# A change to a kernel

A Trainium2 kernel in raw Bass. Each change is traced through the code before it is run; then its result is given, and at the end why.

## The inputs

From the reference program:

~~~python
D_MODEL = 2048
BATCH = 1
SEQ = 256
DEPTH = 1
DILATED_GROUPS = ((128, 1), (512, 4), (2048, 16))
N_ATTN_GROUPS = len(DILATED_GROUPS)
HEADS_PER_GROUP = 4
HEAD_DIM = 128
N_ATTN_HEADS = N_ATTN_GROUPS * HEADS_PER_GROUP
QKV_W = N_ATTN_HEADS * HEAD_DIM
ATTN_OUT = HEADS_PER_GROUP * HEAD_DIM
REL_BUCKETS = 32
REL_MAX_DIST = 2048
D_INNER = 2 * D_MODEL
SSM_HEAD_DIM = 64
SSM_HEADS = D_INNER // SSM_HEAD_DIM
SSM_GROUPS = 8
HEADS_PER_SSM_GROUP = SSM_HEADS // SSM_GROUPS
D_STATE = 128
CONV_K = 4
CHUNK = 128
CONV_DIM = D_INNER + 2 * SSM_GROUPS * D_STATE
D_FF = ((8 * D_MODEL // 3 + 255) // 256) * 256
SPLITS = (QKV_W, QKV_W, QKV_W, D_INNER, CONV_DIM, SSM_HEADS, D_MODEL, D_MODEL)
N_IN = sum(SPLITS)
EPS = 1e-6
BRANCH_WIDTH = D_MODEL // 2
N_BRANCH = 3
PLE_DIM = 256
NORM_EPS = 1e-6
LRU_BLOCK = 64
LRU_BLOCKS = BRANCH_WIDTH // LRU_BLOCK
CONV_WIDTH = 4
LRU_C = 8.0
NSA_HEADS = BRANCH_WIDTH // HEAD_DIM
NSA_KV_HEADS = 2
CMP_BLOCK = 32
CMP_STRIDE = 16
def setup_inputs(seed=0):
    out = dict(first_inputs(seed))
    for name, value in second_inputs(seed + 1).items():
        if name != "x":
            out[name + "_2"] = value
    return out
def setup_inputs(seed=0):
    import zlib
    import numpy as np
    out = dict(_drawn_inputs(seed))
    spreads = {}
    factors = {'b_mod': 3.621,
     'conv_b': 8.0,
     'd_skip': 4.404,
     'ssm_norm_w': 3.161,
     'conv_b_2': 2.744,
     'lru_ba_2': 52.161,
     'lru_bx_2': 22.084,
     'cmp_pos_2': 8.0,
     'nsa_q_gain_2': 8.0,
     'nsa_k_gain_2': 8.0,
     'fox_q_gain_2': 8.0,
     'fox_k_gain_2': 8.0}
    for name, (base, spread) in spreads.items():
        noise = np.random.default_rng([zlib.crc32(name.encode()), seed]).standard_normal(out[name].shape)
        drawn = base * np.exp(spread * noise) if base else spread * noise
        out[name] = jnp.asarray(drawn.astype(out[name].dtype))
    for name, factor in factors.items():
        out[name] = (out[name] * factor).astype(out[name].dtype)
    return out
~~~

## The kernel

This version passes the check below. Parts that the changes do not touch are left out, as marked.

~~~python
from contextlib import ExitStack
import numpy as np
import concourse.bass as bass
from concourse import mybir
F32 = mybir.dt.float32
F32R = mybir.dt.float32r
ALU = mybir.AluOpType
ACT = mybir.ActivationFunctionType
AX = mybir.AxisListType
P = 128
S = 256
D = 2048
DT = D // P
# ... lines 14 to 19 left out
PHASES = [
    ("qkv", 36, 36), ("dt", 1, 1), ("gs", 16, 16),
# ... lines 22 to 30 stand in the diff
_c = _e = 0
for _n, _k, _r in PHASES:
    C0[_n], E0[_n] = _c, _e
    _c, _e = _c + _k, _e + _r
CHUNKS = _c
KFO = 11
# ... lines 37 to 46 left out
for _n, _k in CST:
# ... lines 48 to 56 left out
def first_and_second_block(nc, w16, w11, wm, cst_d, onehot, xt, pt, wab, cw2, out):
    ctx = ExitStack()
    with ctx:
        BASE = 16512
        CSTB = BASE + 98304
        W = CSTB + 9216
        def sb(name, shape, offset, dt=F32):
            return nc.alloc_sbuf_tensor_at(name, shape, dt, offset=offset)
        def sem(name):
            return ctx.enter_context(nc.semaphore(name))
        raw = sb("raw", [P, 4, 16, P], BASE)
        wlo = sb("wlo", [P, 4, 16, P], BASE, F32R)
        whi = sb("whi", [P, 4, 16, P], BASE + 32768, F32R)
        act2 = sb("act2", [P, DT, 2, S], BASE + 65536, F32R)
        act_hi, act_lo = act2[:, :, 0, :], act2[:, :, 1, :]
# ... lines 72 to 87 left out
        rstd = sb("rstd", [P, S], CSTB + 8192)
        def C(name, a=0, n=1):
            return cst[:, CO[name] + a:CO[name] + a + n]
# ... lines 91 to 102 left out
        qkv = sb("qkv", [P, 36, S], W)
# ... lines 104 to 143 left out
        tf = sb("tf", [P, 4, S], W + 90112)
# ... lines 145 to 170 stand in the diff
        kp_lo = sb("kp_lo", [P, 2, 32, 30], R2 + 35840, F32R)
        cw2s = sb("cw2s", [P, 2, 2, P], R2 + 43520)
        hc = sb("hc", [P, 2, 2, 30], R2 + 45568)
        hct = sb("hct", [30, 2, 256], R2 + 20480)
# ... lines 175 to 182 stand in the diff
        fx = sb("fx", [P, 24, S], R2)
# ... lines 184 to 187 left out
        m2_hi, m2_lo = m2_2[:, :, 0, :], m2_2[:, :, 1, :]
# ... lines 189 to 192 left out
        accp = ctx.enter_context(nc.psum_tensor("accp", [P, 2, 512], F32))
# ... lines 194 to 199 stand in the diff
        raw_in = [sem(f"raw_in{i}") for i in range(4)]
        hi_done = sem("hi_done")
        lo_done = sem("lo_done")
        used = sem("used")
        evac = sem("evac")
        summed = sem("summed")
        shaped = sem("shaped")
# ... lines 207 to 212 left out
        quarter = sem("quarter")
        quarter_hi = sem("quarter_hi")
        quarter_lo = sem("quarter_lo")
# ... lines 216 to 220 left out
        rq, rm, rv, rs = sem("rms_squares"), sem("rms_sum"), sem("rms_recip"), sem("rms_root")
        acts_ok = sem("acts_ok")
# ... lines 223 to 237 left out
        y_mm, y_ev, sq_ok = sem("y_mm"), sem("y_ev"), sem("sq_ok")
# ... lines 239 to 245 stand in the diff
            "conv", "weights", "mm", "gates", "logs", "exps", "squares", "roots", "y"))
        lam_x = sem("lam")
        yb_ok = sem("yb_ok")
# ... lines 249 to 251 left out
        hn_ok = sem("head_normed")
# ... lines 253 to 259 stand in the diff
        YB = (3, 4, 0, 1)
        B2, _b = {}, 0
# ... lines 262 to 265 left out
        NSA_N = [0, 2, 4, 6, 12, 16]
# ... lines 267 to 282 stand in the diff
        MORDER = [0, 4, 1, 5, 2, 6, 3, 7] + list(range(8, 24))
        MSTAGES = [(0, 13, mraw_a, 4), (13, 16, mraw_b, 4), (16, 19, mraw_b, 4), (19, 20, mraw_w, 2), (20, 24, mraw_c, 2)]
        MACC = (macc, macp)
# ... lines 286 to 339 left out
        def _(pool):
            def lo_quarter(n, src):
                pool.wait_ge(quarter_hi, n + 1)
                t = slice(4 * (n % 4), 4 * (n % 4) + 4)
# ... lines 344 to 363 stand in the diff
                if wide:
                    both = x2.rearrange("p a n -> p (a n)")
                    if not last:
                        pe.matmul(acc, wh, both, start=first, stop=False, skip_group_check=True)
                    mm = pe.matmul(acc[:, 0:S], wl, x2[:, 0, :], start=False, stop=False, skip_group_check=True)
                    if last:
                        mm = pe.matmul(acc, wh, both, start=first, stop=True, skip_group_check=True)
                else:
                    pe.matmul(acc[:, 0:S], wh, x2[:, 0, :], start=first, stop=False)
                    pe.matmul(acc[:, 0:S], wh, x2[:, 1, :], start=False, stop=False)
                    mm = pe.matmul(acc[:, 0:S], wl, x2[:, 0, :], start=False, stop=last)
# ... lines 375 to 380 stand in the diff
# ... lines 381 to 393 left out
            def first_chunk(c, e, n):
                def rhs(k):
                    if k % 4 == 0:
                        pe.wait_ge(quarter_lo, 4 * n + k // 4 + 1)
                    return acts(k)
                chunk(c, e, rhs)
# ... lines 400 to 541 left out
            def late(rhs, k0, sm, n):
                def f(k):
                    if k == k0:
                        pe.wait_ge(sm, n)
                    return rhs(k)
                return f
# ... lines 548 to 590 left out
            def sixteen(ph, rhs=acts, first=None):
                def part(i):
                    for j in range(8):
                        chunk(C0[ph] + j + 8 * i, E0[ph] + j + 8 * i, first if first and i + j == 0 else rhs)
                part(0)
                for i in range(1, 2):
                    part(i)
            def halves(c, e, rhs, kts, ms=1):
                pe.wait_ge(lo_done, c + 1)
                for h in range(2):
                    n = 8 // kts // ms
                    for r in range(n):
                        eh = e + (h * n + r)
                        pe.wait_ge(*out_of(eh - 1))
                        for m in range(ms):
# ... lines 606 to 630 stand in the diff
# ... lines 631 to 634 left out
                for t in range(4):
                    for w in range(2):
                        mm = pe.matmul(pw[:, t, w * S:(w + 1) * S], wabs[:, t, w, :], uc[:, 4 * i + t, :], start=True, stop=True)
# ... lines 638 to 644 stand in the diff
# ... lines 645 to 648 left out
                src = hq_[:, n % 2, :] if cols == 512 else kcs[:, 0, :]
                pe.matmul(pw[:, 5, 0:cols], ones[:, :], src, start=True, stop=True).then_inc(hm, 1)
# ... lines 651 to 669 left out
            for j in range(8):
# ... lines 671 to 675 left out
                for h in range(2):
                    for k in range(4 * h, 4 * h + 4):
                        kk = 8 * (j % 4) + k
                        wh, wl = (w[:, c % 4, 2 * k:2 * k + 2, :].rearrange("p a n -> p (a n)") for w in (whi, wlo))
# ... lines 680 to 682 left out
                    mm.then_inc(used, 1)
            pe.wait_ge(*out_of(E0["cmp"] + 2))
# ... lines 685 to 691 stand in the diff
                pe.matmul(pw[:, 0, 0:30], cw2s[:, 0, m, :], hc[:, 0, m, :], start=m == 0, stop=m == 1)
            for x in range(2):
                for m in range(2):
# ... lines 695 to 701 stand in the diff
# ... lines 702 to 748 left out
            def attention(b0, b1, ph):
                att_logits(b0)
                for b in range(b0, b1):
# ... lines 752 to 767 stand in the diff
                if 2 <= c < 18 and c % 2 == 0:
                    head_sum(6 + c // 2)
# ... lines 770 to 780 stand in the diff
# ... lines 781 to 789 left out
        def _(act):
            def hi(c):
# ... lines 792 to 794 left out
                if c >= 4:
                    act.wait_ge(used, 2 * (c - 4) + 2)
                k = KFO if C0["fo"] <= c < C0["lx"] else 16
                act.activation(whi[:, c % 4, 0:k, :], raw[:, c % 4, 0:k, :], ACT.Copy).then_inc(hi_done, 1)
            def split_hi(c):
# ... lines 800 to 806 stand in the diff
# ... lines 807 to 809 left out
            act.activation(cact[:, :], C("c", 0, 16), ACT.Silu).then_inc(cact_ok, 1)
            act.wait_ge(x_in, 16)
            act.activation(sqT[:, :, :], xT[:, :, :], ACT.Square).then_inc(rq, 1)
# ... lines 813 to 932 left out
            def shape(e, buf, func, **kw):
                act.wait_ge(*out_of(e + 1))
                act.activation(buf, buf, func, **kw).then_inc(shaped, 1)
# ... lines 936 to 982 left out
            act.wait_ge(acts_ok, 4)
            act.wait_ge(used, 2 * C0["fo"])
            act.wait_ge(x1_st, 16)
            act.dma_start(x1r[:, :, :].rearrange("p k n -> p (k n)"), x1_d).then_inc(x1_in, 16)
            for i in range(0, 8):
                for m in range(2):
# ... lines 989 to 998 stand in the diff
                    for j in range(4):
                        c, e = C0[ph] + j + 4 * i, E0[ph] + j + 4 * i
# ... lines 1001 to 1012 stand in the diff
            for i in range(2):
                for j in range(4):
# ... lines 1015 to 1026 left out
                    if j == 0:
                        act.wait_ge(lru_mm, i + 1)
                        if not i:
                            act.dma_start(wabs[:, :, :, :], wab[:, 4:8]).then_inc(wab_in, 16)
                        for t in range(4):
# ... lines 1032 to 1039 stand in the diff
            split_hi(c + 2)
            act.wait_ge(spx, 2)
            act.activation(sft[32:40, 1, :], sft[32:40, 0, :], ACT.Exp, scale=-1.0).then_inc(spe, 1)
            act.wait_ge(*out_of(E0["bf"] + 1))
            act.activation(zf[0:24, :], zf[0:24, :], ACT.Sigmoid).then_inc(zf_ok, 1)
# ... lines 1045 to 1054 left out
            for c in range(20):
# ... lines 1056 to 1059 left out
                if c - 2 in NSA_N:
                    if c == 2:
                        act.wait_ge(gn_ok, 1)
                    act.wait_ge(*out_of(E0["nq"] + c))
# ... lines 1064 to 1066 left out
            for j in range(8):
                split_hi(C0["cmp"] + j + 1)
# ... lines 1069 to 1080 stand in the diff
                               pw[:, 2 + n % 2, :].rearrange("p (m t d) -> p m t d", m=2, t=2), ACT.Copy).then_inc(tp_ev, 1)
            act.wait_ge(kc_mm, 1)
            act.activation(kcT[:, :], pw[:, 0, 0:30], ACT.Copy)
            act.activation(kcs[:, 0, :], pw[:, 0, 0:30], ACT.Square).then_inc(hq, 1)
# ... lines 1085 to 1091 stand in the diff
                    kind, h0, q = BATCH[b]
                    n = P * (q + 1) if kind else 15
                    l = (lg3 if kind == 3 else lg2)[:, b % 2]
                    act.wait_ge(aA, 8 + b + 1)
                    for r in range(4):
# ... lines 1097 to 1104 stand in the diff
                    pt = (pT3 if kind == 3 else pT2)[:, b % 2].rearrange("p (r t) n -> p r t n", t=2)
                    rows, k = (P, q + 1) if kind else (15, 1)
# ... lines 1107 to 1117 stand in the diff
                if 3 <= c < 19 and c % 2:
                    head_root(7 + (c - 3) // 2, hr_[:, :], he_[:, :])
                if 2 <= c < 18 and c % 2 == 0:
                    act.wait_ge(*out_of(E0["fx"] + c))
                    head_squares(6 + c // 2, two(fx, c - 2))
                if c >= 19 and c % 2:
                    copy_out(8 + (c - 19) // 2, vn3[:, :, c - 19:c - 17, :])
# ... lines 1125 to 1134 stand in the diff
            for c in range(2):
                split_hi(C0["ple"] + c + 1)
                for h in range(2):
                    act.wait_ge(used, 2 * (C0["ple"] + c) + h + 1)
# ... lines 1139 to 1150 left out
        def _(dve):
# ... lines 1152 to 1158 left out
            def split_lo(c):
                lo(c + 1)
            def add(c, e, out):
                dve.wait_ge(used, 2 * c + 2)
                dve.tensor_reduce(out, accp[:, e % 2, :].rearrange("p (a n) -> p n a", a=2), AX.X, ALU.add).then_inc(summed, 1)
# ... lines 1164 to 1173 left out
            def pair(hi, lo, src):
                dve.tensor_copy(hi, src)
                dve.drain()
                return dve.tensor_tensor(lo, src, hi.bitcast(F32), ALU.subtract)
# ... lines 1178 to 1186 left out
            def newton(r, v, tmp):
                dve.tensor_tensor(tmp, r, r, ALU.mult)
                dve.drain()
                dve.tensor_tensor(tmp, tmp, v, ALU.mult)
                dve.drain()
                dve.tensor_scalar(tmp, tmp, -0.5, 1.5, ALU.mult, ALU.add)
                dve.drain()
                dve.tensor_tensor(r, r, tmp, ALU.mult)
                dve.drain()
# ... lines 1196 to 1262 left out
            def low_quarter(n, src):
                dve.wait_ge(quarter_hi, n + 1)
                t = slice(4 * (n % 4), 4 * (n % 4) + 4)
                dve.tensor_tensor(act_lo[:, t, :], src[:, t, :], act_hi[:, t, :].bitcast(F32), ALU.subtract).then_inc(quarter_lo, 1)
# ... lines 1267 to 1511 left out
            for i in range(0, 8):
                for m in range(2):
# ... lines 1514 to 1519 left out
                    fin = Cd("fin", i * 2 + m)
# ... lines 1521 to 1523 left out
                    dve.tensor_scalar(sqt, sqt, fin, None, ALU.mult)
# ... lines 1525 to 1556 stand in the diff
                ins = dve.memset(ub2[:, n, 0:3], 0.0)
# ... lines 1558 to 1570 left out
            for i in range(2):
# ... lines 1572 to 1593 left out
                for t in range(4):
                    dve.wait_ge(*out_of(E0["lg"] + 4 * i + t + 1))
                    dve.tensor_tensor(gl[:, t, :], gl[:, t, :], lt[:, t, :], ALU.mult)
                    dve.drain()
# ... lines 1598 to 1633 stand in the diff
            f = slice(32, 40)
# ... lines 1635 to 1666 left out
            for c in range(2, 20):
# ... lines 1668 to 1677 left out
                if c == 14:
# ... lines 1679 to 1686 stand in the diff
# ... lines 1687 to 1705 left out
            def att_scale(b):
# ... lines 1707 to 1723 left out
                for r in range(4):
                    ins = dve.tensor_scalar(l[:, r, :], l[:, r, :], r_[:, r:r + 1], None, ALU.mult)
                ins.then_inc(aB, 1)
            def att_moved(b):
# ... lines 1728 to 1730 left out
# ... lines 1731 to 1770 stand in the diff
# ... lines 1771 to 1798 left out
def tiles(w, kt=16):
    k, m = w.shape
    return w.reshape(k // P // kt, kt, P, m // P, P).transpose(3, 0, 2, 1, 4)
# ... lines 1802 to 1821 left out
def pack(a):
    f = lambda n: np.asarray(a[n])
    w_in = f("w_in")[0]
    chunks = [tiles(w_in[:, 0:4608])]
# ... lines 1826 to 1839 left out
    w2 = f("w_in_2")[0]
    b2 = f("b_in_2")[0]
    o2, at2 = {}, 0
    for name, n in (("lx", 1024), ("lg", 1024), ("q", 1024), ("kv", 1536), ("bg", 24), ("ng", 1024),
                    ("fx", 3072), ("ff", 8), ("fg", 1024), ("mg", 6144)):
        o2[name] = slice(at2, at2 + n)
        at2 += n
    mg = [slice(o2["mg"].start + 2048 * b, o2["mg"].start + 2048 * b + 2048) for b in range(3)]
    def gates(v):
        out = np.zeros(v.shape[:-1] + (P,), v.dtype)
        out[..., 0:24] = v[..., o2["bg"]]
        out[..., 32:40] = v[..., o2["ff"]]
        return out
# ... lines 1853 to 1863 stand in the diff
    w16 = np.concatenate([c.reshape(-1, P, 16, P) for c in chunks])
# ... lines 1865 to 1874 left out
    put("fin", per_tile(f("final_norm_w")))
# ... lines 1876 to 1885 left out
    put("b2", per_tile(np.concatenate(order)))
# ... lines 1887 to 1892 left out
    for name, src in (("gnq", "nsa_q_gain_2"), ("gnk", "nsa_k_gain_2"), ("gfq", "fox_q_gain_2"), ("gfk", "fox_k_gain_2")):
        put(name, f(src)[0][:, None])
    put("ln2", per_tile(f("ln_gain_2")[0]))
# ... lines 1896 to 1912 left out
def kernel(**inputs):
# ... lines 1914 to 1919 left out
    args = [nc.dram_tensor(k, arrays[k].shape, _mybir.dt.float32, kind="ExternalInput").ap() for k in _NAMES]
    args.append(nc.dram_tensor("out_dram", (P, DT * S), _mybir.dt.float32, kind="ExternalOutput").ap())
# ... lines 1922 to 1925 left out
~~~

## The check

Each version is built for the chip and then run in the instruction-level simulator with its race detector on. The run must end, and the outputs must be finite and agree with the reference within bounds. A version can fail by a data race, a semaphore race, a deadlock, NaN or inf, wrong values, a read of memory that it has not written, or a refusal by the build. The simulator fills memory that was never written with NaN and refuses most reads of bytes that still belong to an earlier tile.

## Change 1, to the kernel above

~~~diff
--- before.py
+++ after.py
@@ -22,9 +22,8 @@
     ("ssm0", 40, 40), ("sp0", 16, 16), ("ssm1", 40, 40), ("sp1", 16, 16),
     ("ap", 4, 8), ("ga", 16, 16), ("wo", 16, 16),
     ("fi", 88, 88), ("fo", 64, 16),
-    ("lx", 8, 8), ("lg", 8, 8), ("wba", 8, 16), ("mga", 16, 16),
-    ("bf", 1, 1), ("nq", 20, 20), ("cmp", 8, 2), ("ng", 8, 8), ("wbb", 8, 16), ("mgb", 16, 16),
-    ("fx", 24, 24), ("fg", 8, 8), ("wbc", 8, 16), ("mgc", 16, 16),
+    ("lx", 8, 8), ("lg", 8, 8), ("bf", 1, 1), ("nq", 20, 20), ("cmp", 8, 2), ("bra", 24, 32),
+    ("ng", 8, 8), ("fx", 24, 24), ("brb", 24, 32), ("fg", 8, 8), ("brc", 24, 32),
     ("w2", 16, 16), ("ple", 2, 8), ("pg", 16, 16),
 ]
 C0, E0 = {}, {}
@@ -145,26 +144,28 @@
         hf = sb("hf", [P, 2, S], W + 94208)
         x1r = sb("x1r", [P, DT, S], BASE + 81920)
         ssum = sb("ssum", [P, 2, S], W + 96256)
-        x2T = sb("x2T", [P, DT, S], W)
+        x2T = sb("x2T", [P, DT, S], W + 49152)
+        root3 = sb("root3", [P, S], W + 12288)
         accM = sb("accM", [P, DT, S], W + 16384)
-        sqF = sb("sqF", [P, DT, S], W + 49152)
+        sqF = sb("sqF", [P, DT, S], W + 65536)
         yb2 = sb("yb2", [P, 8, 2, S], W + 32768, F32R)
         yb_hi, yb_lo = yb2[:, :, 0, :], yb2[:, :, 1, :]
-        gate = sb("gate", [P, 8, S], W + 40960)
         R2 = W + 49152
-        proj = sb("proj", [P, DT, S], R2)
+        stat = sb("stat", [P, 6, S], R2)
         tm2 = sb("tm2", [P, 4, S], W + 98304)
         t3 = sb("t3", [P, 2, S], W + 102400)
-        uc = sb("uc", [P, 8, S], R2)
-        gl = sb("gl", [P, 4, S], R2 + 8192)
-        lr, li, lt, la, lw = (sb(n, [P, 4, S], R2 + 12288 + 4096 * k) for k, n in enumerate(("lr", "li", "lt", "la", "lw")))
-        wabs = sb("wabs", [P, 4, 2, P], R2 + 32768)
-        ub2 = sb("ub2", [P, 2, 259], R2 + 36864)
+        uc = sb("uc", [P, 8, S], R2 + 20480)
+        gl = sb("gl", [P, 4, S], R2 + 28672)
+        lw = sb("lw", [P, 4, S], R2 + 32768)
+        lr, li, lt = (sb(n, [P, 4, S], W + 4096 * k) for k, n in enumerate(("lr", "li", "lt")))
+        la = sb("la", [P, 4, S], W + 98304)
+        wabs = sb("wabs", [P, 4, 2, P], R2 + 36864)
+        ub2 = sb("ub2", [P, 2, 259], R2 + 40960)
         lcon = sb("lcon", [P, 6, 8], CSTB + 7968)
         zf = sb("zf", [P, S], CSTB + 6272)
         gn = sb("gn", [P, 2, 24], CSTB + 7296)
         cn = sb("cn", [P, 2, 8], CSTB + 7488)
-        sft = sb("sft", [P, 5, S], W + 32768)
+        sft = sb("sft", [P, 5, S], W + 4096)
         nk = sb("nk", [P, 20, S], R2)
         kp = sb("kp", [P, 2, 32, 30], R2 + 20480)
         kp_hi = sb("kp_hi", [P, 2, 32, 30], R2 + 28160, F32R)
@@ -175,8 +176,8 @@
         vcn = sb("vcn", [15, 2, P], R2 + 46080)
         kcT = sb("kcT", [P, 30], R2 + 47104)
         kcs = sb("kcs", [P, 5, 30], R2 + 47232)
-        hq_ = sb("hsq", [P, 2, 512], W + 32768)
-        hr_, hv_, ht_, he_ = (sb(n, [P, 512], W + 36864 + 2048 * k) for k, n in enumerate(("hroot", "hval", "htmp", "hrec")))
+        hq_ = sb("hsq", [P, 2, 512], W)
+        hr_, hv_, ht_, he_ = (sb(n, [P, 512], W + 4096 + 2048 * k) for k, n in enumerate(("hroot", "hval", "htmp", "hrec")))
         lg2 = sb("lg2", [P, 2, 4, S], R2 + 20480)
         pT2 = sb("pT2", [P, 2, 8, P], R2 + 28672)
         vn2 = sb("vn2", [P, 2, 4, P], R2 + 36864)
@@ -194,6 +195,7 @@
         pw = ctx.enter_context(nc.psum_tensor("pw", [P, 6, 512], F32))
         x1_d = nc.dram_tensor("x1_d", [P, DT * S], F32, kind="Internal").ap()
         ac_d = nc.dram_tensor("ac_d", [SG, 8 * S], F32, kind="Internal").ap()
+        x1f_d = nc.dram_tensor("x1f_d", [P, DT * S], F32, kind="Internal").ap()
         gs_d = nc.dram_tensor("gs_d", [P, DT * S], F32, kind="Internal").ap()
         br_d = nc.dram_tensor("br_d", [4, 3 * 512], F32, kind="Internal").ap()
         bw_d = nc.dram_tensor("bw_d", [4, P, 3 * 512], F32, kind="Internal").ap()
@@ -239,7 +241,7 @@
         ssq_mm, ssq_v, ssq_r, grp = sem("ssq_mm"), sem("ssq_v"), sem("ssq_r"), sem("grp_done")
         gs_st, gs_in = sem("gs_st"), [sem("gs_in0"), sem("gs_in1")]
         x1_st, x1_in = sem("x1_st"), sem("x1_in")
-        mg_ok, hid_ok, m2_ok, mgb_ok, x1_ok, gs_used = (sem(n) for n in ("mg_ok", "hid_ok", "m2_ok", "mgb_ok", "x1_ok", "gs_used"))
+        mg_ok, hid_ok, m2_ok, x1_ok, gs_used, x1f_st = (sem(n) for n in ("mg_ok", "hid_ok", "m2_ok", "x1_ok", "gs_used", "x1f_st"))
         pad_ok = sem("pad_ok")
         out_ok, out_st = sem("out_ok"), sem("out_st")
         uc_ok, wab_in, lru_mm, lru_g, lru_l, lru_e, lru_w, lru_q, lru_y = (sem("lru_" + n) for n in (
@@ -253,7 +255,7 @@
         hct_mm, hct_ev = sem("hidden_turned"), sem("hidden_moved")
         p_ok, p_land, h_ok = sem("p_ok"), sem("p_land"), sem("h_ok")
         SH0, _p = {}, 0
-        for name, n in (("ga", 16), ("fi", 44), ("mga", 16), ("mgb", 16), ("mgc", 16), ("pg", 16)):
+        for name, n in (("ga", 16), ("fi", 44), ("pg", 16)):
             SH0[name] = _p
             _p += n
         NMOD1 = 8
@@ -267,16 +269,26 @@
         BATCH = [(kind, 4 * g, q) for g in range(2) for q in (1, 0) for kind in range(3)]
         BATCH += [(3, 4 * g, q) for g in range(2) for q in (1, 0)]
         NSA_B = 12
-        RIDES = {b: [b + 1] for b in range(1, 7)} | {NSA_B + b: [2 * b, 2 * b + 1] for b in range(4)}
+        RIDES = {b: [2 * b + 2, 2 * b + 3] for b in range(10)} | {10: [22], 11: [23]}
+        RIDES |= {NSA_B + b: [4 * b + n for n in range(4)] for b in range(4)}
         CLOSED = [n for n, b in enumerate(BATCH) if b[0] >= 2]
         UNITS = [(j, q) for j in range(4) for q in (1, 0)]
         GS = [[3 + 2 * u, 4 + 2 * u] if u < 5 else [8 + u] for u in range(8)]
-        SUMS = ("qkv", "dt", "sp0", "sp1", "ga", "wo", "fi", "fo", "wba", "mga", "wbb", "mgb", "wbc", "mgc", "w2", "pg")
-        FREED, _n = [], {True: 0, False: 0}
+        SUMS = ("qkv", "dt", "sp0", "sp1", "ga", "wo", "fi", "fo", "w2", "pg")
+        TRIPLES = ("lx",)
+        FREED, WIDE, REGION, _n = [], [], [], {True: 0, False: 0}
         for name, _, r in PHASES:
-            for _ in range(r):
-                _n[name in SUMS] += 1
-                FREED.append((name in SUMS, _n[name in SUMS]))
+            for i in range(r):
+                by_dve = name in SUMS or name[:2] == "br" and i % 4 >= 2
+                _n[by_dve] += 1
+                triple = name in TRIPLES and i < 3
+                e = len(FREED)
+                REGION.append(((e + 1) % 2 if triple and i == 0 else E0[name] % 2 if triple else e % 2, 1 if triple and i == 2 else 0))
+                WIDE.append(name in SUMS and not triple)
+                FREED.append((by_dve, _n[by_dve]))
+        def acc_of(e):
+            bank, half = REGION[e]
+            return accp[:, bank, :] if WIDE[e] else accp[:, bank, half * S:half * S + S]
         def out_of(n):
             by_dve, count = FREED[n - 1]
             return (summed if by_dve else evac), count
@@ -344,20 +356,17 @@
                 nc.gpsimd.tensor_tensor(act_lo[:, t, :], src[:, t, :], act_hi[:, t, :].bitcast(F32), ALU.subtract).then_inc(quarter_lo, 1)
             for m in range(4, 8):
                 lo_quarter(m, sq1)
-            for m in range(8, 12):
-                lo_quarter(m, accM)
         @block.tensor
         def _(pe):
             def chunk(c, e, rhs, nk=16, start=True, stop=True):
                 if start and e >= 2:
                     pe.wait_ge(*out_of(e - 1))
                 pe.wait_ge(lo_done, c + 1)
-                wide = FREED[e][0]
                 for k in range(nk):
                     x2 = rhs(k)
                     wh, wl = whi[:, c % 4, k, :], wlo[:, c % 4, k, :]
                     first, last = start and k == 0, stop and k == nk - 1
-                    mm = product(accp[:, e % 2, :], wh, wl, x2, first, last, wide)
+                    mm = product(acc_of(e), wh, wl, x2, first, last, WIDE[e])
                     if k == 7 or k == nk - 1:
                         mm.then_inc(used, 1)
             def product(acc, wh, wl, x2, first, last, wide):
@@ -375,6 +384,21 @@
                 return mm
             def acts(k):
                 return act2[:, k]
+            def triple(c, e, n):
+                pe.wait_ge(*out_of(e))
+                for q in range(4):
+                    pe.wait_ge(quarter_lo, 4 * n + q + 1)
+                    for i in range(3):
+                        if q == 0:
+                            pe.wait_ge(lo_done, c + i + 1)
+                        for k in range(4 * q, 4 * q + 4):
+                            wh, wl = whi[:, (c + i) % 4, k, :], wlo[:, (c + i) % 4, k, :]
+                            acc = acc_of(e + i)
+                            pe.matmul(acc, wh, act_hi[:, k, :], start=k == 0 and i < 2, stop=False, skip_group_check=True)
+                            pe.matmul(acc, wh, act_lo[:, k, :], start=False, stop=False, skip_group_check=True)
+                            mm = pe.matmul(acc, wl, act_hi[:, k, :], start=False, stop=k == 15, skip_group_check=True)
+                        if q == 3:
+                            mm.then_inc(used, 2)
             def mod_block(n):
                 pe.wait_ge(macc_ok, n + 1)
                 if n:
@@ -606,25 +630,25 @@
                             for k in range(kts):
                                 kk = 8 * h + (r * ms + m) * kts + k
                                 x2 = rhs(k)
-                                acc = accp[:, eh % 2, m * S:(m + 1) * S] if ms > 1 else accp[:, eh % 2, :]
-                                mm = product(acc, whi[:, c % 4, kk, :], wlo[:, c % 4, kk, :], x2, k == 0, k == kts - 1, ms == 1)
+                                acc = accp[:, eh % 2, m * S:(m + 1) * S]
+                                mm = product(acc, whi[:, c % 4, kk, :], wlo[:, c % 4, kk, :], x2, k == 0, k == kts - 1, False)
                     mm.then_inc(used, 1)
-            def branch(ph, n):
-                if n == 7:
-                    pe.wait_ge(acts_ok, n)
-                def half(i):
-                    for j in range(4):
-                        def rhs(k):
-                            if n > 7 and i + j == 0 and k % 4 == 0:
-                                pe.wait_ge(yb_ok, 2 * (n - 8) + k // 4 + 1)
-                            return yb2[:, k]
-                        halves(C0["wb" + ph] + j + 4 * i, E0["wb" + ph] + 2 * j + 8 * i, rhs, 8)
-                half(0)
-                for i in range(1, 2):
-                    half(i)
-                sixteen("mg" + ph)
-            first_chunk(C0["lx"], E0["lx"], 2)
-            for j in range(1, 8):
+            def branch_chunk(ph, n):
+                c, e = C0["br" + ph] + n, E0["br" + ph] + n // 3 * 4 + n % 3
+                if n % 3 < 2:
+                    chunk(c, e, acts)
+                    return
+                def rhs(k):
+                    if n == 2 and ph == "a" and k == 0:
+                        pe.wait_ge(acts_ok, 7)
+                    if n == 2 and ph == "b" and k == 0:
+                        pe.wait_ge(yb_ok, 8)
+                    if n == 2 and ph == "c":
+                        pe.wait_ge(yb_ok, 8 + k + 1)
+                    return yb2[:, k]
+                halves(c, e, rhs, 8)
+            triple(C0["lx"], E0["lx"], 2)
+            for j in range(3, 8):
                 chunk(C0["lx"] + j, E0["lx"] + j, acts)
             for i in range(2):
                 chunk(C0["lg"] + 4 * i, E0["lg"] + 4 * i, acts)
@@ -638,7 +662,6 @@
                 mm.then_inc(lru_mm, 1)
                 for j in range(1, 4):
                     chunk(C0["lg"] + 4 * i + j, E0["lg"] + 4 * i + j, acts)
-            branch("a", 7)
             chunk(C0["bf"], E0["bf"], acts)
             def head_sum(n, cols=512):
                 pe.wait_ge(hq, n + 1)
@@ -685,7 +708,7 @@
             for n in range(4):
                 mm = pe.transpose(pw[:, 4, 30 * n:30 * n + 30], hct[0:30, n // 2, n % 2 * P:n % 2 * P + P], ident[0:30, 0:30])
             mm.then_inc(hct_mm, 1)
-            chunk(C0["ng"], E0["ng"], acts)
+            branch_chunk("a", 0)
             pe.wait_ge(cw2_in, 16)
             pe.wait_ge(hct_ev, 1)
             for m in range(2):
@@ -695,7 +718,7 @@
                     mm = pe.matmul(pw[0:15, 1, x * P:(x + 1) * P], hc[:, 1, m, 15 * x:15 * x + 15], cw2s[:, 1, m, :], start=m == 0, stop=m == 1)
             mm.then_inc(kc_mm, 1)
             transposes([nk[:, n, :] for n in (14, 15, 18, 19)], 6)
-            chunk(C0["ng"] + 1, E0["ng"] + 1, acts)
+            branch_chunk("a", 1)
             head_sum(6, 30)
             def att_logits(b):
                 kind, h0, q = BATCH[b]
@@ -752,16 +775,16 @@
                     if b + 1 < b1:
                         att_logits(b + 1)
                     rides = RIDES.get(b, [])
-                    for c in rides[1:]:
-                        chunk(C0[ph] + c - 1, E0[ph] + c - 1, acts)
+                    for n in rides[:-1]:
+                        branch_chunk(ph, n)
                     if b > b0:
                         att_values(b - 1)
-                    for c in rides[-1:]:
-                        chunk(C0[ph] + c, E0[ph] + c, acts)
+                    branch_chunk(ph, rides[-1])
                     att_turn(b)
                 att_values(b1 - 1)
-            attention(0, NSA_B, "ng")
-            branch("b", 8)
+            attention(0, NSA_B, "a")
+            for c in range(8):
+                chunk(C0["ng"] + c, E0["ng"] + c, acts)
             for c in range(25):
                 if c < 24:
                     chunk(C0["fx"] + c, E0["fx"] + c, acts)
@@ -770,11 +793,16 @@
                 if c >= 18 and c % 2 == 0:
                     pe.wait_ge(*out_of(E0["fx"] + c))
                     transposes([fx[:, c - 2, :], fx[:, c - 1, :]], c // 2 - 1)
-            attention(NSA_B, len(BATCH), "fg")
-            branch("c", 9)
+            attention(NSA_B, len(BATCH), "b")
+            for n in range(16, 24):
+                branch_chunk("b", n)
+            for c in range(8):
+                chunk(C0["fg"] + c, E0["fg"] + c, acts)
+            for n in range(24):
+                branch_chunk("c", n)
             merged2 = lambda k: m2_2[:, k]
             pe.wait_ge(m2_ok, 1)
-            sixteen("w2", merged2, late(merged2, 15, acts_ok, 10))
+            sixteen("w2", merged2, late(merged2, 15, acts_ok, 8))
             pe.wait_ge(p_ok, 1)
             for c in range(2):
                 halves(C0["ple"] + c, E0["ple"] + 4 * c, lambda k: p2[:, k], 2, ms=2)
@@ -800,7 +828,8 @@
                 hi(c + 1)
             def take(c, e, out, func=ACT.Copy, n=S, rows=P, **kw):
                 act.wait_ge(used, 2 * c + 2)
-                act.activation(out, accp[0:rows, e % 2, 0:n], func, **kw).then_inc(evac, 1)
+                bank, half = REGION[e]
+                act.activation(out, accp[0:rows, bank, half * S:half * S + n], func, **kw).then_inc(evac, 1)
             def root(n, o, v):
                 act.wait_ge(rv, n)
                 act.activation(o, v, ACT.Sqrt).then_inc(rs, 1)
@@ -989,10 +1018,14 @@
                     for q in range(4):
                         c = C0["fo"] + 4 * m + q + 8 * i
                         split_hi(c + 1)
+            act.wait_ge(rq, 3)
+            act.dma_start(x1f_d, x1r[:, :, :].rearrange("p k n -> p (k n)")).then_inc(x1f_st, 16)
             warm_root()
-            root(3, sqF[:, 3, :], sqF[:, 0, :])
-            root(4, rstd[:, :], sqF[:, 4, :])
+            root(3, rstd[:, :], stat[:, 2, :])
+            root(4, root3[:, :], stat[:, 3, :])
             for n in range(8, 12):
+                if n == 10:
+                    act.wait_ge(x1f_st, 16)
                 hi_quarter(n, accM)
             def biased(ph, n, dst, func):
                 for i in range(0, n):
@@ -1001,12 +1034,26 @@
                         split_hi(c + 1)
                         act.wait_ge(post, max(1, j + 4 * i))
                         take(c, e, dst(i, j), func, bias=Cd("b2", i * 4 + (B2[ph] + j)))
-            def branch(ph):
-                for c in range(C0["wb" + ph], C0["mg" + ph]):
-                    split_hi(c + 1)
-                for j in range(16):
-                    split_hi(C0["mg" + ph] + j + 1)
-                    shape(E0["mg" + ph] + j, tm2[:, j % 4, :], ACT.Sigmoid, bias=C("b2", B2["mg" + ph] + j))
+            def branch_take(ph, n):
+                split_hi(C0["br" + ph] + n + 1)
+                if n % 3 < 2:
+                    m = n // 3 * 2 + n % 3
+                    if m >= 4:
+                        act.wait_ge(*out_of(E0["br" + ph] + (m - 4) // 2 * 4 + 2 + m % 2 + 1))
+                    elif m == 0 and ph == "a":
+                        act.wait_ge(acts_ok, 7)
+                    elif m == 0:
+                        act.wait_ge(yb_ok, 8 if ph == "b" else 16)
+                    take(C0["br" + ph] + n, E0["br" + ph] + n // 3 * 4 + n % 3, tm2[:, m % 4, :], ACT.Sigmoid,
+                         bias=C("b2", B2["mg" + ph] + m))
+            def gate_take(ph, t):
+                split_hi(C0[ph] + t + 1)
+                done = 8 if ph == "fg" else 0
+                if t == 0:
+                    act.wait_ge(*out_of(E0["brb" if ph == "fg" else "bra"] + 32))
+                if t >= 4:
+                    act.wait_ge(yb_ok, done + t - 3)
+                take(C0[ph] + t, E0[ph] + t, tm2[:, t % 4, :], ACT.Silu, bias=C("b2", B2[ph] + t))
             act.wait_ge(pad_ok, 1)
             act.dma_start(wabs[:, :, :, :], wab[:, 0:4]).then_inc(wab_in, 16)
             biased("lx", 2, lambda i, j: ub2[:, j % 2, 3:259], ACT.Identity)
@@ -1032,8 +1079,6 @@
                             act.activation(lr[:, t, :], pw[:, t, 0:S], ACT.Sigmoid, bias=C("ba", 4 * i + t))
                             ins = act.activation(li[:, t, :], pw[:, t, S:2 * S], ACT.Sigmoid, bias=C("bx", 4 * i + t))
                         ins.then_inc(lru_g, 1)
-            act.wait_ge(acts_ok, 7)
-            branch("a")
             c, e = C0["bf"], E0["bf"]
             split_hi(c + 1)
             take(c, e, zf[:, :], ACT.Identity, bias=C("b2", B2["bf"]))
@@ -1069,12 +1114,9 @@
                 if j % 4 == 3:
                     c, e = C0["cmp"] + j, E0["cmp"] + j // 4
                     take(c, e, hct[0:30, j // 4, :], ACT.Silu, n=256, rows=30)
-            def gate_of(ph, c):
-                split_hi(C0[ph] + c + 1)
-                take(C0[ph] + c, E0[ph] + c, gate[:, c, :], ACT.Silu, bias=C("b2", B2[ph] + c))
             act.wait_ge(hct_mm, 1)
             act.activation(hc[:, :, :, :].rearrange("p x m n -> p (x m n)"), pw[:, 4, 0:120], ACT.Copy).then_inc(hct_ev, 1)
-            gate_of("ng", 0)
+            branch_take("a", 0)
             def copy_out(n, dst):
                 act.wait_ge(tp_mm, n + 1)
                 act.activation(dst.rearrange("p t m d -> p m t d"),
@@ -1085,7 +1127,7 @@
             act.activation(vcn[:, :, :].rearrange("p a n -> p (a n)"), pw[0:15, 1, 0:256], ACT.Copy).then_inc(kc_ev, 1)
             for n in range(2):
                 copy_out(6 + n, vn2[:, :, 2 * n:2 * n + 2, :])
-            gate_of("ng", 1)
+            branch_take("a", 1)
             head_root(6, kcs[:, 1, :], kcs[:, 2, :])
             def attention(b0, b1, ph):
                 for b in range(b0, b1):
@@ -1097,8 +1139,8 @@
                         kw = {"accum_out": sums[:, b % 2, r:r + 1]} if kind else {}
                         ins = act.activation(l[:, r, 0:n], l[:, r, 0:n], ACT.Exp, bias=nmx[:, b % 2, r:r + 1], **kw)
                     ins.then_inc(aX, 1)
-                    for c in RIDES.get(b, []):
-                        gate_of(ph, c)
+                    for n in RIDES[b]:
+                        branch_take(ph, n)
                     act.wait_ge(aT, 8 + b + 1)
                     if b - b0 >= 2:
                         act.wait_ge(aO, 8 + b - 1)
@@ -1107,11 +1149,11 @@
                     act.activation(pt[0:rows, :, 0:k, :],
                                    pw[0:rows, 2:4, :].rearrange("p b (r t n) -> p (b r) t n", r=2, t=2)[:, :, 0:k, :],
                                    ACT.Copy).then_inc(aC, 1)
-            attention(0, NSA_B, "ng")
-            act.wait_ge(acts_ok, 8)
-            branch("b")
+            attention(0, NSA_B, "a")
+            for t in range(8):
+                gate_take("ng", t)
             split_hi(C0["fx"] + 1)
-            act.wait_ge(mgb_ok, 1)
+            act.wait_ge(yb_ok, 8)
             for c in range(25):
                 if 0 < c < 24:
                     split_hi(C0["fx"] + c + 1)
@@ -1125,10 +1167,16 @@
                 if c < 24:
                     take(C0["fx"] + c, E0["fx"] + c, fx[:, c, :], ACT.Identity, bias=C("b2", B2["fx"] + c))
             copy_out(11, vn3[:, :, 6:8, :])
-            attention(NSA_B, len(BATCH), "fg")
-            act.wait_ge(acts_ok, 9)
-            branch("c")
-            act.wait_ge(acts_ok, 10)
+            attention(NSA_B, len(BATCH), "b")
+            for n in range(16, 24):
+                branch_take("b", n)
+            for t in range(8):
+                gate_take("fg", t)
+            act.wait_ge(yb_ok, 16)
+            act.dma_start(x2T[:, :, :].rearrange("p k n -> p (k n)"), x1f_d).then_inc(x1_in, 16)
+            for n in range(24):
+                branch_take("c", n)
+            act.wait_ge(acts_ok, 8)
             act.dma_start(p_in[:, :, :], pt).then_inc(p_land, 16)
             for j in range(16):
                 split_hi(C0["w2"] + j + 1)
@@ -1525,32 +1573,29 @@
                     dve.drain()
                     dve.scalar_tensor_tensor(ssum[:, 1:2, :], sqt, fin, ssum[:, 1:2, :], ALU.mult, ALU.add)
             dve.drain().then_inc(rq, 1)
-            v3, rec3, tmp, root3, rec4, w, v4, both = (sqF[:, k, :] for k in (1, 0, 2, 3, 4, 5, 7, 8))
+            v3, w, rec, rec3, tmp = (stat[:, k, :] for k in range(5))
             dve.wait_ge(rm, 3)
             dve.tensor_scalar(v3, pw[:, 4, 0:S], 1.0 / D, EPS, ALU.mult, ALU.add)
-            dve.drain()
-            dve.reciprocal(rec3, v3).then_inc(rv, 1)
             dve.tensor_scalar(w, pw[:, 4, S:2 * S], 1.0 / D, None, ALU.mult)
-            dve.tensor_tensor(lcon[:, 0:2, :].rearrange("p a k -> p (a k)"), C("fin", 0, 16), C("ln2", 0, 16), ALU.mult)
             dve.drain()
             dve.scalar_tensor_tensor(w, v3, EPS, w, ALU.mult, ALU.add)
             dve.drain()
-            dve.reciprocal(rec4, w)
-            dve.drain()
-            dve.tensor_tensor(rec4, rec4, v3, ALU.mult).then_inc(rv, 1)
-            dve.tensor_tensor(v4, w, rec3, ALU.mult)
+            dve.reciprocal(rec, w).then_inc(rv, 1)
+            dve.reciprocal(rec3, v3).then_inc(rv, 1)
+            dve.tensor_tensor(lcon[:, 0:2, :].rearrange("p a k -> p (a k)"), C("fin", 0, 16), C("ln2", 0, 16), ALU.mult)
             dve.wait_ge(rs, 3)
-            newton(root3, v3, tmp)
+            newton(rstd[:, :], w, tmp)
+            def normed(m):
+                for k in range(4 * m, 4 * m + 4):
+                    ins = dve.scalar_tensor_tensor(accM[:, k, :], x1r[:, k, :], lcon[:, k // 8, k % 8:k % 8 + 1], rstd[:, :], ALU.mult, ALU.mult)
+                ins.then_inc(quarter, 1)
+            normed(0)
+            for m in range(1, 4):
+                normed(m)
+                low_quarter(7 + m, accM)
+            low_quarter(11, accM)
             dve.wait_ge(rs, 4)
-            newton(rstd[:, :], v4, tmp)
-            dve.tensor_tensor(both, root3, rstd[:, :], ALU.mult)
-            dve.drain()
-            for m in range(4):
-                for k in range(4 * m, 4 * m + 4):
-                    ins = dve.scalar_tensor_tensor(accM[:, k, :], x1r[:, k, :], lcon[:, k // 8, k % 8:k % 8 + 1], both, ALU.mult, ALU.mult)
-                for k in range(4 * m, 4 * m + 4):
-                    ins2 = dve.scalar_tensor_tensor(x2T[:, k, :], x1r[:, k, :], C("fin", k), root3, ALU.mult, ALU.mult)
-                ins2.then_inc(quarter, 1)
+            newton(root3[:, :], v3, tmp)
             for _ in range(2):
                 dve.drain().then_inc(acts_ok, 1)
             for n in range(2):
@@ -1598,36 +1643,24 @@
                     ins = pair(yb_hi[:, 4 * i + t, :], yb_lo[:, 4 * i + t, :], gl[:, t, :])
                 ins.then_inc(lru_y, 1)
             dve.drain().then_inc(acts_ok, 1)
-            def branch(ph):
-                for j in range(16):
-                    c, e = C0["wb" + ph] + j // 2, E0["wb" + ph] + j
-                    if j % 2 == 0:
-                        split_lo(c + 1)
-                    dve.wait_ge(used, 2 * c + j % 2 + 1)
-                    dve.tensor_reduce(proj[:, j, :], accp[:, e % 2, :].rearrange("p (a n) -> p n a", a=2), AX.X, ALU.add).then_inc(summed, 1)
-                def merge(m):
-                    o = accM[:, m, :] if ph == "a" else t3[:, m % 2, :]
-                    dve.wait_ge(shaped, SH0["mg" + ph] + m + 1)
-                    ins = dve.tensor_tensor(o, proj[:, m, :], tm2[:, m % 4, :], ALU.mult)
-                    if ph != "a":
-                        dve.drain()
-                        ins = dve.tensor_tensor(o if ph == "c" else accM[:, m, :], o, accM[:, m, :], ALU.add)
-                    if ph == "c":
-                        dve.drain()
-                        ins = pair(m2_hi[:, m, :], m2_lo[:, m, :], o)
-                    return ins
-                for j in range(16):
-                    c, e = C0["mg" + ph] + j, E0["mg" + ph] + j
-                    split_lo(c + 1)
-                    add(c, e, tm2[:, j % 4, :])
-                    if j:
-                        ins = merge(j - 1)
-                if ph == "c":
-                    ins.then_inc(m2_ok, 1)
-                ins = merge(15)
-                if ph == "b":
-                    ins.then_inc(mgb_ok, 1)
-            branch("a")
+            def branch_post(ph, n):
+                split_lo(C0["br" + ph] + n + 1)
+                if n % 3 == 2:
+                    for h in range(2):
+                        m = n // 3 * 2 + h
+                        e = E0["br" + ph] + n // 3 * 4 + 2 + h
+                        o = accM[:, m, :] if ph == "a" else t3[:, h, :]
+                        dve.wait_ge(*out_of(e - 1))
+                        dve.wait_ge(used, 2 * (C0["br" + ph] + n) + h + 1)
+                        dve.tensor_tensor(o, acc_of(e), tm2[:, m % 4, :], ALU.mult).then_inc(summed, 1)
+                        if ph != "a":
+                            dve.drain()
+                            dve.tensor_tensor(o if ph == "c" else accM[:, m, :], o, accM[:, m, :], ALU.add)
+                        if ph == "c":
+                            dve.drain()
+                            ins = pair(m2_hi[:, m, :], m2_lo[:, m, :], o)
+                            if m == 14:
+                                ins.then_inc(m2_ok, 1)
             split_lo(C0["bf"] + 1)
             split_lo(C0["nq"] + 1)
             dve.wait_ge(*out_of(E0["bf"] + 1))
@@ -1679,8 +1712,8 @@
                     dve.tensor_tensor(kall(kp_lo), kall(kp), kall(kp_hi).bitcast(F32), ALU.subtract).then_inc(kp_ok, 1)
             for j in range(8):
                 split_lo(C0["cmp"] + j + 1)
-            split_lo(C0["ng"] + 1)
-            split_lo(C0["ng"] + 2)
+            branch_post("a", 0)
+            branch_post("a", 1)
             dve.wait_ge(kc_ev, 1)
             rms_root(None, pw[:, 5, 0:30], kcs[:, 3, :], P, kcs[:, 1, :], sems=((hm, 7), hv, (hr, 7), kcs[:, 4, :], kcs[:, 2, :]))
             dve.scalar_tensor_tensor(kcT[:, :], kcT[:, :], C("gnk"), kcs[:, 1, :], ALU.mult, ALU.mult)
@@ -1731,40 +1764,47 @@
                 dve.wait_ge(aO, 8 + b + 1)
                 dve.tensor_copy((fx if kind == 3 else nk)[:, h0:h0 + 4, q * P:(q + 1) * P],
                                 pw[:, 4, :].rearrange("p (r n) -> p r n", r=4)).then_inc(aF, 1)
-            def gated(ph, src, g):
-                t = slice(4 * g, 4 * g + 4)
-                dve.wait_ge(*out_of(E0[ph] + 4 * g + 4))
-                dve.drain()
-                dve.tensor_tensor(src[:, t, :], src[:, t, :], gate[:, t, :], ALU.mult)
+            def gated(ph, src, t):
+                dve.wait_ge(*out_of(E0[ph] + t + 1))
+                dve.drain()
+                dve.tensor_tensor(src[:, t, :], src[:, t, :], tm2[:, t % 4, :], ALU.mult)
                 dve.drain()
                 pair(yb_hi[:, t, :], yb_lo[:, t, :], src[:, t, :]).then_inc(yb_ok, 1)
-            def attention(b0, b1, ph, src):
+            def attention(b0, b1, ph):
                 att_bias(b0)
                 for b in range(b0, b1):
                     if b + 1 < b1:
                         att_bias(b + 1)
                     att_scale(b)
-                    rides = RIDES.get(b, [])
-                    for c in rides[1:]:
-                        split_lo(C0[ph] + c)
+                    rides = RIDES[b]
+                    for n in rides[:-1]:
+                        branch_post(ph, n)
                     if b > b0:
                         att_moved(b - 1)
-                    for c in rides[-1:]:
-                        split_lo(C0[ph] + c + 1)
-                    if b == (b0 + b1) // 2 + 1:
-                        gated(ph, src, 0)
+                    branch_post(ph, rides[-1])
                 att_moved(b1 - 1)
-                gated(ph, src, 1)
-                dve.drain().then_inc(acts_ok, 1)
-            attention(0, NSA_B, "ng", nk)
-            branch("b")
+            attention(0, NSA_B, "a")
+            for t in range(8):
+                split_lo(C0["ng"] + t + 1)
+                gated("ng", nk, t)
             for c in range(24):
                 split_lo(C0["fx"] + c + 1)
                 if 3 <= c < 19 and c % 2:
                     n = (c - 3) // 2
                     head_norm(7 + n, two(fx, 2 * n), C("gfq") if n < 4 else C("gfk"))
-            attention(NSA_B, len(BATCH), "fg", fx)
-            branch("c")
+            attention(NSA_B, len(BATCH), "b")
+            for n in range(16, 24):
+                branch_post("b", n)
+            for t in range(8):
+                split_lo(C0["fg"] + t + 1)
+                gated("fg", fx, t)
+            for n in range(24):
+                branch_post("c", n)
+                if n == 2:
+                    dve.wait_ge(x1_in, 32)
+                if n % 3 == 2:
+                    for k in range(n // 3 * 2, n // 3 * 2 + 2):
+                        dve.scalar_tensor_tensor(x2T[:, k, :], x2T[:, k, :], C("fin", k), root3[:, :], ALU.mult, ALU.mult)
             dve.drain().then_inc(acts_ok, 1)
             dve.wait_ge(p_land, 16)
             pair(p_hi[:, :, :], p_lo[:, :, :], p_in[:, :, :]).then_inc(p_ok, 1)
@@ -1853,11 +1893,14 @@
     wb = f("w_branch_2")[0]
     def branch(b):
         return wb[b].reshape(8, P, 8, 2, P).transpose(2, 1, 3, 0, 4).reshape(8, P, 16, P)
+    def merged(b):
+        gate, proj = tiles(w2[:, mg[b]]), branch(b)
+        return np.stack([gate[0::2], gate[1::2], proj[:, None]], 1).reshape(24, 1, P, 16, P)
     hidden = f("cmp_w1_2")[0].reshape(8, 8, P, 256).transpose(0, 2, 1, 3).reshape(8, 1, P, 16, P)
-    chunks += [tiles(w2[:, o2["lx"]]), tiles(w2[:, o2["lg"]]), branch(0), tiles(w2[:, mg[0]]),
-               tiles(gates(w2)), tiles(w2[:, o2["q"]]), tiles(w2[:, o2["kv"]]), hidden,
-               tiles(w2[:, o2["ng"]]), branch(1), tiles(w2[:, mg[1]]),
-               tiles(w2[:, o2["fx"]]), tiles(w2[:, o2["fg"]]), branch(2), tiles(w2[:, mg[2]]),
+    chunks += [tiles(w2[:, o2["lx"]]), tiles(w2[:, o2["lg"]]),
+               tiles(gates(w2)), tiles(w2[:, o2["q"]]), tiles(w2[:, o2["kv"]]), hidden, merged(0),
+               tiles(w2[:, o2["ng"]]), tiles(w2[:, o2["fx"]]), merged(1),
+               tiles(w2[:, o2["fg"]]), merged(2),
                tiles(f("w_out_2")[0]),
                f("w_ple_2")[0].reshape(2, P, 2, 8, P).transpose(2, 1, 3, 0, 4).reshape(2, P, 16, P),
                tiles(f("w_ple_gate_2")[0])]
~~~

### Trace

1. Diff in order.
- PHASES: the wb/mg phases become bra/brb/brc at (24, 32), reordered.
- SBUF: x2T, sqF, uc, gl, lw, lr/li/lt, la, wabs, ub2, sft, hsq and the head buffers move; root3 and stat are added; gate and proj go.
- x1f_d and x1f_st are added; mgb_ok goes.
- RIDES, SUMS and FREED change; TRIPLES, WIDE and REGION pick an accp bank and half.
- Pool loses quarters 8 to 11.
- PE gains `triple` and `branch_chunk`.
- ACT gains the x1f store and reload, `branch_take` and `gate_take`.
- DVE gets new norm arithmetic, `branch_post`, per-tile `gated` and a late x2T. Host packing gains `merged`.

2. Indices. Evacuations before lx: 36+1+16+40+16+40+16+8+16+16+88+16 = 309. Chunks: 36+1+16+40+16+40+16+4+16+16+88+64 = 353. So E0["lx"]=309 and C0["lx"]=353. REGION: e=309 is bank 0 half 0, e=310 is bank 1 half 0, e=311 is bank 1 half 1, e=312 is bank 0, e=313 is bank 1.

3. Does `triple` start on free banks? `pe.wait_ge(*out_of(e))` is FREED[308], the last fo sum; DVE sums are in order, so both banks are empty. Next, e=312 waits for FREED[310], and ACT order puts the e=309 take before it. e=313 waits for FREED[311], so both halves of bank 1 are out. Entry and exit close.

4. Is the accumulation right with no start for i=2? `start=k == 0 and i < 2`: the start of i=1 clears bits over all of bank 1, as the Trainium skill's PSUM page states. Columns S:2S are then clear when i=2 first writes, so it overwrites and later adds. No later start occurs in that bank. Values hold.

5. Can `triple` deadlock on weights? At q=0, i=2 waits for `lo_done` 356, so chunk 355 must be split. `split_hi(c)` runs `hi(c + 1)`; in `biased` at j=0, `split_hi(354)` does hi(355) before take(353). Its reuse wait is used >= 2*351+2, long met. The DVE side of lx is left out; the same distance exists in `split_lo`. No cycle appears.

6. Who touches bank 1 while i=2 is unfinished? In q=3, i=0 finishes and increments `used` by 2, to 708. Then i=1 runs k=12..15 and increments to 710. Then PE issues the twelve matmuls of i=2, k=12..15, into `accp[:, 1, 256:512]`. ACT at j=1 has `act.wait_ge(used, 2 * c + 2)` with c=354, which is 710, then reads `accp[:, 1, 0:256]`. The other guard, `act.wait_ge(post, max(1, j + 4 * i))`, is post >= 1, already needed at j=0. Nothing makes ACT wait for 712, which i=2 gives. The read of e=310 is therefore unordered with PE writes into the same bank on all four quadrants. The columns are disjoint, but the Trainium skill's PSUM page says disjoint columns of one bank and quadrant still collide.

7. Might timing hide it? After take(353), ACT runs hi(356), 2048 elements at 0.833 ns plus 186, about 1.9 us. PE still owes 24 matmuls of 256 columns, at least about 2.6 us at the skill's warm rate. take(354) can fall near 2.3 us, before the last i=2 write. The margin is small either way, and no semaphore enforces it.

8. New norm. w = mean(xf²) + EPS*v3, rec = 1/w, `root(3, rstd, stat[:, 2])`, then `newton(rstd, w, tmp)`. The product of the two old roots squared is 1/(s + EPS*v3), so the fold is exact. root3 is 1/sqrt(v3). Drains stand between dependent steps, and `rs` orders ACT's roots.

9. Does act2 overwrite x1r too early? x1r starts at BASE+81920, which is act2 tile 8. Quarter 10 writes x1r tiles 0 to 7, after normed(0) and normed(1) and after ACT's `x1f_st` wait of 16. DVE's low_quarter(10) waits for quarter_hi 11, behind the same wait. Quarter 11 follows normed(3). This closes.

10. Branch loops. n=0,1 give gates m=0,1 in tm2; n=2 gives projections at e offsets 2 and 3. DVE waits `out_of(e - 1)`, the matching gate's take, then `used` 2c+1 and 2c+2. For m=4, ACT waits for E offset 3, the projection m=0 that read slot 0; m=5 waits for offset 4. The last, m=15, waits for offset 24, which is m=11. Parity of e keeps PE's wait on the same bank. Host `merged` stacks gate 2n, gate 2n+1, proj n, which agrees.

11. Rides: b=0..9 give n=2..21, then 22 and 23; NSA_B+0..3 give 0..15, with 16..23 after. Chunks 0 and 1 of bra ride before. ACT, PE and DVE share the order.

12. Reused bytes. la and tm2 share W+98304; `acts_ok` 7 precedes gate m=0. lr at W against hsq: `gn_ok` comes after the LRU work. root3 at W+12288..13312 lies past lt and the head buffers, which end at 12288. x2T over fx is loaded after `yb_ok` 16, and DVE waits for `x1_in` 32. acts_ok totals 8. The placement of m2_2 and some attention buffers is left out.

13. The arithmetic, counts and buffer moves hold where printed. The one open place is step 6: ACT reads half 0 of accp bank 1 on a signal given while PE still fills half 1. A checker of bank conflicts would meet that first, at the start of lx. A checker that compares only bytes, or a schedule that delays ACT, would let it by. The forecast is a data race on the PSUM bank, with real room for a pass.

Verdict before the run: it fails with a data race (chance of passing: 46 in 100).

### Result

The version failed with a data race.

~~~text
PsumBankConflict: PSUM bank conflict (core 0): Activation READ(accp) and the earlier PE WRITE(accp) both use PSUM bank 1, partitions 0-31, and nothing orders them: the earlier instruction is PE instruction #13090 and engine Activation is only synchronized with PE instructions through #13078.
Prior Instruction I-15551 :  PE Matmult out=[dt.float32@accp_set+768:[[1024, 128], [1, 256]]] in=[dt.float32r@act2_52_set+7680:[[8192, 128], [1, 256]], dt.float32r@wlo_50_set+8064:[[8192, 128], [1, 128]]] start_tensor_calc=False stop_tensor_calc=True tile_size=(128, 128) tile_position=(0, 0)  update:S[used]+=2
Current Instruction I-26661 : ACT Activation wait:S[used]>=710 out=[dt.float32@ub2_135_set+262:[[518, 128], [1, 256]]] in=[dt.float32@accp_set+512:[[1024, 128], [1, 256]], dt.float32@cst_53_set+479:[[1339, 128], [1, 1]], 1, 0] func=ActivationFunctionType.Identity  update:S[evac]++1
~~~

## Trying a fix

Step 6 found it: the message's wait `used` >= 710 is ACT's `take` of chunk 354, reading `accp` offset 512, while PE #13090, chunk 355's matmul at offset 768, adds 712's increment. That take must wait for 712; no other phase splits a bank between unfinished chunks.

~~~diff
--- before.py
+++ after.py
@@ -828,5 +828,5 @@
                 hi(c + 1)
             def take(c, e, out, func=ACT.Copy, n=S, rows=P, **kw):
-                act.wait_ge(used, 2 * c + 2)
+                act.wait_ge(used, 2 * c + (4 if c == C0["lx"] + 1 else 2))
                 bank, half = REGION[e]
                 act.activation(out, accp[0:rows, bank, half * S:half * S + n], func, **kw).then_inc(evac, 1)
~~~

With 712 awaited, every write of `triple` into bank 1 precedes ACT's first read there. No cycle should arise: `triple` never waits for this take, ACT has already run hi(355) before take(353), and the next PE chunk waits for this take only after `triple` ends. The main risk is a second fault behind this one, in the moved buffers or the interleaved attention, whose left-out lines cannot be traced; that keeps the chance moderate. Chance of passing: 66 in 100.

The patched version passed the check.

The run confirms that waiting for 712 ends the bank conflict and that the build and values hold; the patched version was not run on a chip. The patch cures the fault, because every matmul of `triple` now precedes ACT's read. It gives up only the overlap of that one `take` with the last twelve matmuls of i=2. The forecast's case against a cycle leaves out the DVE side of `lx`, whose lines are left out. No other printed place needs mending.

## Why change 1 failed

The rule is in the Trainium skill's PSUM page: two engines on one bank and quadrant at once collide even at disjoint columns, raising `PSUM_COLLISION`, and colliding reads mostly return wrong data. A chip would be harmed whenever the accesses overlap (not run). The wait line stood in the original kernel too. There `accp[:, e % 2, :]` gave neighbouring evacuations different banks, and PE waited for `out_of(e - 1)` before reusing one.

The trace in hindsight. The forecast was right, and step 6 decided it. Step 7 is an estimate, not run; the failure does not depend on it, since the checker asks for an order and found none. One clause of step 13 is false: a schedule that delays ACT would not let the fault by, because the message names the last matmul of i=2 as the earlier instruction and still objects.

Step 12 rests partly on left-out lines: "`gn_ok` comes after the LRU work" has no printed increment of `gn_ok`. Step 5 leaves the DVE side of `lx` unproved. The pass of the patched version, which leaves those places alone, settles both for the simulator. The message settles step 13's doubt about a checker that compares only bytes: this one objects by bank.

To carry over. When a change packs two accumulation groups that finish at different times into one PSUM bank, check that each read by another engine is ordered, before or after, against every matmul of every group that writes the same bank and quadrant, not only against its own group's.
